# A change to a kernel

A Trainium2 kernel in raw Bass. Each change is traced through the code before it is run; then its result is given, and at the end why.

## The inputs

From the reference program:

~~~python
D_MODEL = 1024
BATCH = 1
SEQ = 128
DEPTH = 2
DEC_BATCH = 1
DEC_SEQ = 512
PAST_LEN = 128
GRID_W = 64
H_A = 4
DK_A = 128
DV_A = 128
CONV_K = 3
CHUNK = 64
H_B = 4
DQK_B = 64
DV_B = 2 * DQK_B
H_C = 8
NOPE_C = 128
ROPE_C = 64
V_C = 128
Q_LORA = 384
KV_LORA = 256
D_FF = 2816
N_EXPERTS = 8
TOP_K = 2
D_FF_EXPERT = 1408
ROPE_BASE = 10000.0
Q_BLOCK = 128
EPS = 1e-6
EVEN_IN_SIZES = (H_A * DK_A, H_A * DK_A, H_A * DV_A, H_A * DV_A, H_A, H_A, H_A, H_A,
                 H_B * 2 * DQK_B, H_B * 2 * DQK_B, H_B * DV_B)
EVEN_IN = sum(EVEN_IN_SIZES)
ODD_IN = Q_LORA + KV_LORA + ROPE_C
kernel_name = 'hybrid_deltanet_diffattn_mla_dit_step'
f32 = jnp.float32
~~~

The reference program's inputs, by name, type and shape:

~~~text
x_prompt: float32 [1, 128, 1024]
x_sample: float32 [1, 512, 1024]
state_delta: float32 [1, 1, 2, 4, 128, 128]
cache_diff_k: float32 [1, 1, 4, 128, 128]
cache_diff_v: float32 [1, 1, 4, 128, 128]
cache_mla_ckv: float32 [1, 1, 128, 256]
cache_mla_krope: float32 [1, 1, 128, 64]
c: float32 [1, 1024]
c_ctx: float32 [1024]
mod_w: float32 [2, 1024, 6144]
mod_b: float32 [2, 6144]
norm_mix: float32 [2, 1024]
norm_ffn: float32 [2, 1024]
final_norm: float32 [1024]
ev_w_in: float32 [1, 1024, 3600]
ev_conv_w: float32 [1, 3, 1536]
ev_a_log: float32 [1, 2, 4]
ev_dt_bias: float32 [1, 2, 4]
ev_onorm: float32 [1, 128]
ev_lambda: float32 [1, 4, 64]
ev_subln: float32 [1, 128]
ev_w_out: float32 [1, 1024, 1024]
ffn_w_gu: float32 [1, 1024, 5632]
ffn_w_down: float32 [1, 2816, 1024]
od_w_in: float32 [1, 1024, 704]
od_q_norm: float32 [1, 384]
od_kv_norm: float32 [1, 256]
od_w_uq: float32 [1, 384, 1536]
od_w_ukv: float32 [1, 256, 2048]
od_w_out: float32 [1, 1024, 1024]
moe_router: float32 [1, 1024, 8]
moe_w_gu: float32 [1, 8, 1024, 2816]
moe_w_down: float32 [1, 8, 1408, 1024]
~~~

## The kernel

This version passes the check below. Parts that the changes do not touch are left out, as marked.

~~~python
from contextlib import ExitStack
import numpy as np
import concourse.bass as bass
from concourse import mybir
ALU = mybir.AluOpType
ACT = mybir.ActivationFunctionType
AX = mybir.AxisListType
F32 = mybir.dt.float32
U32 = mybir.dt.uint32
P = 128
D = 1024
KD = D // P
SEQ, DEC_SEQ, PAST = 128, 512, 128
T = SEQ + DEC_SEQ
NT = T // P
HT = T // 2
TK = T + PAST
SEGS = ((0, SEQ, 0), (SEQ, T, 1))
H = 4
HC = 8
ROPE = 64
FC = 2816 // P
NE = 8
EC = 1408 // P
WS = 5
WB = 2048
LEVELS = 7
NEG = -30000.0
EPS = 1e-6
LAM_INIT = 0.8 - 0.6
LK = 11
C_ID, C_ONE, C_TRI, C_NEG, C_LVL, C_ROT = 0, 128, 256, 512, 768, 768 + LEVELS * 256
C_IOTA = C_ROT + 128
C_EPS = C_IOTA + 8
C_COLS = C_EPS + 1
S_NORM, S_MODB, S_CONV = 0, 40, 136
S_ONORM, S_SUBLN, S_QN, S_KVN, S_DTB, S_ALOG, S_C = 172, 173, 174, 177, 179, 187, 195
S_COLS = S_C + 16
class Ring:
    def __init__(self, slots):
        self.slots, self.used, self.stages = slots, [0] * slots, {}
    def plan(self, stage, each, turns=1):
        per = [(each - s + self.slots - 1) // self.slots for s in range(self.slots)]
        self.stages[stage] = (list(self.used), per, each, turns)
        self.used = [u + turns * p for u, p in zip(self.used, per)]
    def use(self, stage, j, turn=0):
        before, per, _, _ = self.stages[stage]
        s = j % self.slots
        return s, turn * per[s] + before[s] + j // self.slots
class Steps:
    def __init__(self, eng, sem):
        self.eng, self.sem, self.n, self.off = eng, sem, 0, 0
    def did(self, ins):
        ins.then_inc(self.sem, 1)
        self.n += 1
    def sync(self):
        self.eng.wait_ge(self.sem, self.n + self.off)
    def then(self, ins):
        self.did(ins)
        self.sync()
    def loop(self, turn, each):
        self.start, self.off = self.n, turn * each
    def end(self, each, turns):
        assert self.n - self.start == each, (self.n - self.start, each)
        self.n, self.off = self.start + each * turns, 0
def spread(ap, axis, n):
    v = ap.unsqueeze(axis)
    shape = list(v.shape)
    shape[axis] = n
    return v.broadcast_to(shape)
def attention_items(heads):
    return [(h, t) for h in range(heads) for t in range(NT)]
def attention_plan(heads, streams):
    items = attention_items(heads)
    plan = []
    for i in range(len(items) + 2):
        if i < len(items):
            plan += [("scores", i, s) for s in range(streams)]
        if 1 <= i <= len(items):
            plan.append(("turn", i - 1, 0))
        if i >= 2:
            plan.append(("values", i - 2, 0))
    return plan
def program(nc, I, O):
    with ExitStack() as ctx:
        def sb(name, shape, dt=F32):
            return ctx.enter_context(nc.sbuf_tensor(name, shape, dt))
        def sem(name):
            return ctx.enter_context(nc.semaphore(name))
        wring = sb("wring", [P, WS, WB])
        xT = sb("xT", [P, KD * T])
        hT = sb("hT", [P, KD, T])
        tmp = sb("tmp", [P, KD * T])
        arena = sb("arena", [P, 25600])
        cst = sb("cst", [P, C_COLS])
        cossin = sb("cossin", [P, 2, DEC_SEQ])
        wsm = sb("wsm", [P, S_COLS])
# ... lines 98 to 105 left out
        gates_sb = sb("gates_sb", [P, 5 * 16])
        dsm = sb("dsm", [P, 7, 2, NT, H])
        att = sb("att", [P, 16])
        osd = sb("osd", [P, NT * H])
        ps = ctx.enter_context(nc.psum_tensor("ps", [P, 4, 1024], F32))
        def pair(slot, n=HT):
            return ps[:, slot, :].rearrange("p (b n) -> p b n", b=2)[:, :, 0:n]
        ident, ones = cst[:, C_ID:C_ID + P], cst[:, C_ONE:C_ONE + P]
        tri = [cst[:, C_TRI + d * P:C_TRI + (d + 1) * P] for d in range(2)]
        rot = cst[:, C_ROT:C_ROT + P]
        iota8 = cst[:, C_IOTA:C_IOTA + 8]
        eps = cst[:, C_EPS:C_EPS + 1]
        cos, sin = cossin[:, 0, :], cossin[:, 1, :]
        def chunks(base, n, width):
            return arena[:, base:base + n * width].rearrange("p (n w) -> p n w", n=n)
        xc = xT[:, :].rearrange("p (k t) -> p k t", k=KD)
# ... lines 122 to 130 left out
        dE, dM, dC, dD, dT1 = (tmp[:, i * 1024:(i + 1) * 1024] for i in range(5))
        Sst = [hT[:, :, :].rearrange("p k t -> p (k t)")[:, i * 1024:(i + 1) * 1024] for i in range(2)]
        actT = chunks(0, FC, T)
        yacc = chunks(11 * T, NT, D)
        sg = tmp[:, 0:2 * T].rearrange("p (b t) -> p b t", b=2)
        qn, qr, kn, vC = chunks(0, HC, T), chunks(5120, 4, T), chunks(7680, HC, TK), chunks(13824, NT + 1, 1024)
        krT, ckv, cq = arena[:, 19968:19968 + TK], chunks(20736, 2, TK), chunks(22272, 3, T)
# ... lines 138 to 143 left out
        ps_full = [sem(f"ps_full{s}") for s in range(4)]
        ps_free = [sem(f"ps_free{s}") for s in range(4)]
# ... lines 146 to 156 left out
            sem(n) for n in ("gb_ready", "e_in", "e_out", "c_ready", "dt_ready"))
        s_zero, r_ready, vd_ready = sem("s_zero"), sem("r_ready"), sem("vd_ready")
        os_ready, od_ready, on_ready = sem("os_ready"), sem("od_ready"), sem("on_ready")
        top_ready, top_exp, yacc_zero = sem("top_ready"), sem("top_exp"), sem("yacc_zero")
        kv_out, state_out, mla_out, y_out = (sem(n) for n in ("kv_out", "state_out", "mla_out", "y_out"))
        R = Ring(4)
        plan_b, plan_c = attention_plan(H, 2), attention_plan(HC, 1)
        rope_order = [("P", 0)] + [x for c in range(1, 8) for x in (("P", c), ("R", c - 1))] + [("R", 7)]
        uq_order = [("P", 0)] + [x for c in range(1, 4) for x in (("P", c), ("R", c - 1))] + [("R", 3)]
        DL = 4 + 3 * (LEVELS - 1) - 1
        SCAN = [(0, 0), (1, 4), (2, 3), (3, 2), (4, 1)]
        for stage, each, turns in (
                ("lam", 2, 1), ("mod", 2, 12), ("norm0", 1, 1), ("qkv", 12, 1), ("z", 4, 1), ("gat", 1, 1),
                ("qk", 16, 1), ("vb", NT, 1), ("l2", 8, 1), ("att0", len(plan_b), 1), ("obn", H, 1),
                ("cum", 1, 1), ("tri", DL * NT, 1), ("scan", 5 * NT, 1), ("onrm", NT, 1), ("eo", 4, 2),
                ("norm1", 1, 1), ("fgu", 2 * EC, 2), ("fdn", 2, 4),
                ("norm2", 1, 1), ("oi", 7, 1), ("mlan", 2, 1), ("uqn", HC, 1), ("uqr", 8, 1), ("kn", HC, 1),
                ("vv", NT + 1, 1), ("att1", len(plan_c), 1), ("oo", 4, 2),
                ("norm3", 1, 1), ("rt", 1, 1), ("moe", 2 * EC + 6, NE), ("yt", KD, 1), ("norm4", 1, 1)):
            R.plan(stage, each, turns)
        def take(stage, j, turn=0):
            s, n = R.use(stage, j, turn)
            if not (isinstance(n, int) and n == 0):
                nc.tensor.wait_ge(ps_free[s], n)
            return s
        def full(eng, stage, j, turn=0):
            s, n = R.use(stage, j, turn)
            eng.wait_ge(ps_full[s], n + 1)
            return s
        def done(eng, stage, j, turn=0):
            s, n = R.use(stage, j, turn)
            eng.wait_ge(ps_free[s], n + 1)
        W = Ring(WS)
        loads = {
# ... lines 191 to 203 left out
            "vv": (I["w_ukv"][1:2], WB, 1, 1, lambda j: ("vv", NT)),
            "oo": (I["w_oo"], WB, 2, 2, lambda j: ("oo", 2 * j + 1)),
            "rt": (I["w_rt"], 64, 1, 1, lambda j: ("rt", 0)),
            "moe": (None, WB, EC + 6, NE, lambda j: ("moe", 2 * j + 1 if j < EC else 2 * EC + 3 * ((j - EC) // 3) + 2)),
        }
        history = [[] for _ in range(WS)]
        for stage, (_, _, each, turns, _) in loads.items():
            W.plan(stage, each, turns)
            for turn in range(turns):
                for j in range(each):
                    history[j % WS].append((stage, j, turn))
        def block(stage, j, turn=0):
            s, n = W.use(stage, j, turn)
            nc.tensor.wait_ge(w_full[s], 16 * (n + 1))
            return wring[:, s, :]
        def load(sync, stage, j, turn=0):
            dram, size, each, _, _ = loads[stage]
            s, n = W.use(stage, j, turn)
            if isinstance(turn, int):
                held = history[s][n - 1] if n else None
            elif j >= WS:
                held = (stage, j - WS, turn)
            else:
                held = (stage, max(i for i in range(each) if i % WS == s), turn - 1)
            if held:
                pstage, pj = loads[held[0]][4](held[1])
                full(sync, pstage, pj, held[2])
            if stage == "moe":
                if j < EC:
                    src = I["w_mgu"][bass.ds(turn * EC + j, 1), :, :]
                else:
                    half, part = (j - EC) // 3, (j - EC) % 3
                    size = 4 * 512 if part < 2 else 3 * 512
                    src = I["w_mdn"][bass.ds(turn * 2 + half, 1), :, part * WB:part * WB + size]
            else:
                src = dram[bass.ds(turn * each + j, 1), :, 0:size]
            sync.dma_start(wring[:, s, 0:size], src.rearrange("a p n -> p (a n)")).then_inc(w_full[s], 16)
        def load_stage(sync, stage):
            each, turns = loads[stage][2:4]
            ahead = min(WS, each)
            for j in range(ahead):
                load(sync, stage, j, 0)
            if turns > 1:
                with sync.Fori(0, turns - 1) as turn:
                    for j in range(ahead, each):
                        load(sync, stage, j, turn)
                    for j in range(ahead):
                        load(sync, stage, j, turn + 1)
            for j in range(ahead, each):
                load(sync, stage, j, turns - 1)
        def mm(out, lhsT, rhs, first, last):
            return nc.tensor.matmul(out, lhsT, rhs, start=first, stop=last)
        def pe_linear(stage, j, turn, weights, source, n=HT):
            s = take(stage, j, turn)
            out = pair(s, n)
            nk = len(weights)
            for half in range(2):
                for k in range(nk):
                    last = mm(out[:, half, :], weights[k], source(k, half * n, half * n + n), k == 0, k == nk - 1)
            last.then_inc(ps_full[s], 1)
            return s
        def from_h(k, a, b):
            return hT[:, k, a:b]
        def cols(w, nk, width, c):
            return [w[:, k * width + c * P:k * width + (c + 1) * P] for k in range(nk)]
        def pe_lam():
# ... lines 270 to 306 left out
        def act_norm(act, n, x_done):
            x_done(act)
            for k in range(KD):
                nc.scalar.activation(tc[:, k, :], xc[:, k, :], ACT.Square).then_inc(sq_ready, 1)
            s = full(act, f"norm{n}", 0)
            nc.scalar.activation(std[:, :].rearrange("p (b n) -> p b n", b=2), pair(s), ACT.Sqrt,
                                 bias=eps, scale=1.0 / D).then_inc(ps_free[s], 1)
            if n < 4:
                m = (0, 3, 6, 9)[n]
                if n == 0:
                    act.wait_ge(modA_ready, 1)
                for k in range(KD):
                    act.wait_ge(hs_ready, 8 * n + k + 1)
                    for a, b, c in SEGS:
                        last = nc.scalar.activation(hT[:, k, a:b], hT[:, k, a:b], ACT.Identity,
                                                    bias=modcol[:, m * 16 + 2 * k + c:m * 16 + 2 * k + c + 1])
                    last.then_inc(h_ready, 1)
# ... lines 324 to 331 left out
        def dve_norm(dve, st, n):
            done(dve, f"norm{n}", 0)
            st.then(nc.vector.reciprocal(std[:, :], std[:, :]))
            if n == 0:
                dve.wait_ge(modA_ready, 1)
            for k in range(KD):
                for a, b, c in (SEGS if n < 4 else ((0, T, 0),)):
                    A = modA[:, n, k, c:c + 1] if n < 4 else wsm[:, S_NORM + 32 + k:S_NORM + 33 + k]
                    last = nc.vector.scalar_tensor_tensor(hT[:, k, a:b], xc[:, k, a:b], A, std[:, a:b],
                                                          ALU.mult, ALU.mult)
                last.then_inc(hs_ready, 1)
# ... lines 343 to 441 left out
        def dve_rope(st, raw_in, dst, s, prompt=True):
# ... lines 443 to 514 left out
                        done(nc.tensor, stage, at[("turn", i, 0)])
# ... lines 516 to 582 left out
        TR = {n: i for i, n in enumerate(["tok", "gram", "grow", "C0"])}
# ... lines 584 to 645 left out
                    done(nc.tensor, "tri", prod(t, "C0" if lv == 1 else ("X", lv - 1)))
# ... lines 647 to 651 left out
                    done(nc.tensor, "tri", prod(t, ("T1", lv)))
                    if lv > 1:
                        done(nc.tensor, "tri", prod(t, ("XT", lv - 1)))
# ... lines 655 to 734 left out
        def pe_scan():
            nc.tensor.wait_ge(s_zero, 1)
            nc.tensor.wait_ge(state_in, 16)
            done(nc.tensor, "tri", prod(NT - 1, ("XT", LEVELS - 1)))
            for i, tiles in enumerate(SCAN):
                S = Sst[min(i, 1)]
# ... lines 741 to 768 left out
        def dve_scan(dve, st):
            dve.wait_ge(decay_out, 1)
            seen = set()
            for i, tiles in enumerate(SCAN):
                S = Sst[min(i, 1)]
# ... lines 774 to 840 left out
        def dve_residual(dve, stage, each, turns, gate):
            with dve.Fori(0, turns) as turn:
                for j in range(each):
                    s = full(dve, stage, j, turn)
                    c = turn * each + j
                    for a, b, at, grp in ((0, SEQ, 0, 0), (SEQ, HT, SEQ, 1), (HT, T, 512, 1)):
                        xs = xT[:, bass.ds(c * T + a, b - a)]
                        last = nc.vector.scalar_tensor_tensor(xs, ps[:, s, at:at + b - a],
                                                              modcol[:, bass.ds(c * 2 + (gate * 16 + grp), 1)], xs,
                                                              ALU.mult, ALU.add)
                    last.then_inc(ps_free[s], 1)
# ... lines 852 to 864 left out
        def act_gate(act, stage, j, turn):
            if j >= 2:
                done(act, stage, 2 * (j - 2) + 1, turn)
            else:
                done(act, stage, 2 * (EC - 1 - j) + 1, turn - 1)
            s = full(act, stage, 2 * j, turn)
            nc.scalar.activation(sg[:, j % 2, :].rearrange("p (b n) -> p b n", b=2), pair(s), ACT.Silu
                                 ).then_inc(ps_free[s], 1)
        def dve_up(dve, stage, j, turn, out):
            done(dve, stage, 2 * j, turn)
            s = full(dve, stage, 2 * j + 1, turn)
            nc.vector.tensor_tensor(out.rearrange("p (b n) -> p b n", b=2),
                                    sg[:, j % 2, :].rearrange("p (b n) -> p b n", b=2), pair(s), ALU.mult
                                    ).then_inc(ps_free[s], 1)
# ... lines 879 to 953 left out
            for t in range(NT + 1):
                s = full(dve, "vv", t)
                nc.vector.tensor_copy(vC[:, t, :], ps[:, s, :]).then_inc(ps_free[s], 1)
        rt = gates_sb[:, 0:NT * NE].rearrange("p (t e) -> p t e", e=NE)
        top = tmp[:, 2 * T:2 * T + NT * 8].rearrange("p (t e) -> p t e", e=8)
        topi = tmp[:, 2 * T + 64:2 * T + 64 + NT * 8].bitcast(U32).rearrange("p (t e) -> p t e", e=8)
        topf = tmp[:, 2 * T + 128:2 * T + 128 + NT * 8].rearrange("p (t e) -> p t e", e=8)
        tw = tmp[:, 2 * T + 192:2 * T + 192 + 3 * NT].rearrange("p (i t) -> p i t", i=3)
        oh = tmp[:, 2 * T + 256:2 * T + 256 + NT * NE].rearrange("p (t e) -> p t e", e=NE)
        def pe_router():
            nc.tensor.wait_ge(h_ready, 32)
            w, s = block("rt", 0), take("rt", 0)
            for t in range(NT):
                for k in range(KD):
                    last = mm(ps[:, s, t * NE:(t + 1) * NE], hT[:, k, t * P:(t + 1) * P], w[:, k * NE:(k + 1) * NE],
                              k == 0, k == KD - 1)
            last.then_inc(ps_full[s], 1)
        def dve_router(dve, st):
            nc.vector.memset(yacc, 0.0).then_inc(yacc_zero, 1)
            s = full(dve, "rt", 0)
            nc.vector.tensor_copy(gates_sb[:, 0:NT * NE], ps[:, s, 0:NT * NE]).then_inc(ps_free[s], 1)
            done(dve, "rt", 0)
            for t in range(NT):
                last = nc.vector.max(top[:, t, :], rt[:, t, :])
            st.then(last)
            for t in range(NT):
                st.then(nc.vector.max_index(topi[:, t, :], top[:, t, :], rt[:, t, :]))
            nc.vector.tensor_copy(topf, topi)
            nc.vector.tensor_tensor(tw[:, 0, :], top[:, :, 1], top[:, :, 0], ALU.subtract).then_inc(top_ready, 1)
            dve.wait_ge(top_exp, 1)
            st.then(nc.vector.tensor_scalar(tw[:, 1, :], tw[:, 0, :], 1.0, None, ALU.add))
            st.then(nc.vector.reciprocal(tw[:, 1, :], tw[:, 1, :]))
            st.then(nc.vector.tensor_tensor(tw[:, 2, :], tw[:, 0, :], tw[:, 1, :], ALU.mult))
            for t in range(NT):
                nc.vector.tensor_scalar(rt[:, t, :], iota8, topf[:, t, 0:1], tw[:, 1, t:t + 1], ALU.is_equal, ALU.mult)
                last = nc.vector.tensor_scalar(oh[:, t, :], iota8, topf[:, t, 1:2], tw[:, 2, t:t + 1],
                                               ALU.is_equal, ALU.mult)
            st.then(last)
            st.then(nc.vector.tensor_tensor(rt, rt, oh, ALU.add))
        def pe_moe():
            with nc.tensor.Fori(0, NE) as e:
                for j in range(EC):
                    w = block("moe", j, e)
                    for u in range(2):
                        pe_linear("moe", 2 * j + u, e, cols(w, KD, 256, u), from_h)
                done(nc.tensor, "moe", 2 * EC - 1, e)
                for half in range(2):
                    w = [block("moe", EC + 3 * half + i, e) for i in range(3)]
                    for q, tiles in enumerate(((0, 1), (2, 3), (4,))):
                        j = 2 * EC + 3 * half + q
                        s = take("moe", j, e)
                        for n, t in enumerate(tiles):
                            for k in range(EC):
                                last = mm(ps[:, s, n * 512:(n + 1) * 512], actT[:, k, t * P:(t + 1) * P],
                                          w[k // 4][:, (k % 4) * 512:(k % 4 + 1) * 512], k == 0, k == EC - 1)
                        last.then_inc(ps_full[s], 1)
        def dve_moe(dve):
            dve.wait_ge(yacc_zero, 1)
            with dve.Fori(0, NE) as e:
                for j in range(EC):
                    dve_up(dve, "moe", j, e, actT[:, j, :])
                for half in range(2):
                    for q, tiles in enumerate(((0, 1), (2, 3), (4,))):
                        s = full(dve, "moe", 2 * EC + 3 * half + q, e)
                        for n, t in enumerate(tiles):
                            y = yacc[:, t, half * 512:(half + 1) * 512]
                            last = nc.vector.scalar_tensor_tensor(
                                y, ps[:, s, n * 512:(n + 1) * 512], gates_sb[:, bass.ds(e + t * NE, 1)], y,
                                ALU.mult, ALU.add)
                        last.then_inc(ps_free[s], 1)
        def pe_moe_out():
            done(nc.tensor, "moe", 2 * EC + 5, NE - 1)
            for c in range(KD):
                s = take("yt", c)
                for t in range(NT):
                    last = nc.tensor.transpose(ps[:, s, t * P:(t + 1) * P], yacc[:, t, c * P:(c + 1) * P], ident)
                last.then_inc(ps_full[s], 1)
        def dve_moe_out(dve):
            for c in range(KD):
                s = full(dve, "yt", c)
                for a, b, grp in SEGS:
                    last = nc.vector.scalar_tensor_tensor(xc[:, c, a:b], ps[:, s, a:b],
                                                          modcol[:, 11 * 16 + 2 * c + grp:11 * 16 + 2 * c + grp + 1],
                                                          xc[:, c, a:b], ALU.mult, ALU.add)
                last.then_inc(ps_free[s], 1)
        block_ = ctx.enter_context(nc.Block())
        @block_.sync
        def _(sync):
            sync.dma_start(wsm[:, :], I["wsm"]).then_inc(consts_in, 16)
            sync.dma_start(cst[:, :], I["cst"]).then_inc(consts_in, 16)
            sync.dma_start(lam_in[:, :], I["lam"]).then_inc(consts_in, 16)
            sync.dma_start(cossin[:, :, :], I["cossin"]).then_inc(consts_in, 16)
            for stage in loads:
                load_stage(sync, stage)
                if stage == "mod":
                    sync.dma_start(xT[:, :], I["x"]).then_inc(x_in, 16)
            sync.wait_ge(hs_ready, 8 * 5)
            sync.dma_start(O["y"], hT[:, :, :].rearrange("p k t -> p (k t)")).then_inc(y_out, 16)
            sync.wait_ge(y_out, 16)
        @block_.gpsimd
        def _(pool):
            pool.dma_start(kT[:, :, T:TK], I["ck"]).then_inc(caches_in, 16)
            pool.dma_start(vB[:, NT, :], I["cv"]).then_inc(caches_in, 16)
            done(pool, "qk", 15)
            pool.dma_start(O["dk"], kT[:, :, 0:SEQ]).then_inc(kv_out, 16)
            done(pool, "vb", 0)
            pool.dma_start(O["dv"], vB[:, 0, :]).then_inc(kv_out, 16)
            full(pool, "vb", NT - 1)
            pool.dma_start(Sst[1], I["state"]).then_inc(state_in, 16)
            pool_delta(pool)
            done(pool, "scan", 4)
            pool.dma_start(O["state"], Sst[0]).then_inc(state_out, 16)
            full(pool, "fdn", 1, 3)
            pool.dma_start(ckv[:, :, T:TK], I["cckv"]).then_inc(mla_caches_in, 16)
            pool.dma_start(krT[:, T:TK], I["ckr"]).then_inc(mla_caches_in, 16)
            done(pool, "oi", 6)
            pool.dma_start(O["kr"], krT[0:ROPE, 0:SEQ]).then_inc(mla_out, 16)
            pool.wait_ge(cn_out, 14)
            pool.dma_start(O["ckv"], ckv[:, :, 0:SEQ]).then_inc(mla_out, 16)
            pool.wait_ge(kv_out, 32)
            pool.wait_ge(state_out, 16)
            pool.wait_ge(mla_out, 32)
        @block_.scalar
        def _(act):
            act.wait_ge(consts_in, 16 * 4)
            nc.scalar.activation(csilu[:, :], wsm[:, S_C:S_C + 16], ACT.Silu).then_inc(csilu_ready, 1)
            for i in range(2):
                s = full(act, "lam", i)
                nc.scalar.activation(lam_e[:, i:i + 1], ps[:, s, 0:1], ACT.Exp).then_inc(ps_free[s], 1)
            act_norm(act, 0, lambda a: (a.wait_ge(x_in, 16), full(a, "mod", 1, 11)))
            act_even_in(act)
            act.wait_ge(qkv_ready, 12)
            act_colnorm(act, "l2", l2_groups, 0, [1.0] * 8)
            att0[2](act)
            done(act, "att0", len(plan_b) - 1)
            act.wait_ge(cn_out, 8)
            act_colnorm(act, "obn", obn_groups, 8, [1 / P] * H)
            act_delta(act)
            act_onorm(act)
            act_norm(act, 1, lambda a: done(a, "eo", 3, 1))
            with act.Fori(0, 2) as turn:
                for j in range(EC):
                    act_gate(act, "fgu", j, turn)
            act_norm(act, 2, lambda a: done(a, "fdn", 1, 3))
            act_odd_in(act)
            act_odd_qkv(act)
            att1[2](act)
            act_norm(act, 3, lambda a: done(a, "oo", 3, 1))
            act.wait_ge(top_ready, 1)
            nc.scalar.activation(tw[:, 0, :], tw[:, 0, :], ACT.Exp).then_inc(top_exp, 1)
            with act.Fori(0, NE) as e:
                for j in range(EC):
                    act_gate(act, "moe", j, e)
            act_norm(act, 4, lambda a: done(a, "yt", KD - 1))
        @block_.vector
        def _(dve):
# ... lines 1110 to 1143 left out
            dve_residual(dve, "oo", 4, 2, 8)
            dve_norm(dve, st, 3)
            dve_router(dve, st)
            dve_moe(dve)
            dve_moe_out(dve)
            dve_norm(dve, st, 4)
        @block_.tensor
        def _(pe):
            pe_lam()
            pe_mod()
            pe_norm(0)
            pe_even_in()
            pe_colnorm("l2", l2_groups, 0)
            pe.wait_ge(caches_in, 32)
            att0[0]()
            pe_colnorm("obn", obn_groups, 8)
            pe_delta()
            pe_scan()
            pe_onorm()
            done(pe, "onrm", NT - 1)
            pe.wait_ge(cn_out, 12)
            pe_out("eo")
            pe_norm(1)
            pe_ffn()
            pe_norm(2)
            pe_odd_in()
            pe_odd_qkv()
            done(pe, "vv", NT)
            done(pe, "uqr", 7)
            att1[0]()
            done(pe, "att1", len(plan_c) - 1)
            pe_out("oo")
            pe_norm(3)
            pe_router()
            pe_moe()
            pe_moe_out()
            pe_norm(4)
def kernel(**inputs):
# ... lines 1182 to 1195 left out
    ident = _np.eye(P)
    before = (i[:, None] <= i[None, :]).astype(_np.float64)
# ... lines 1198 to 1208 left out
            rot[b + j, b + 16 + j] = 1.0
    table = _np.concatenate(
        [ident, _np.ones((P, P)), *masks, *[_np.where(m > 0, 0.0, NEG) for m in masks], *levels, rot,
         _np.broadcast_to(_np.arange(8.0), (P, 8)), _np.full((P, 1), EPS)], axis=1).astype(_np.float32)
    half = ROPE // 2
    inv = (_np.float32(10000.0) ** (-_np.arange(0, half, 2, dtype=_np.float32) / _np.float32(half))).astype(_np.float32)
    tokens = _np.arange(DEC_SEQ)
# ... lines 1216 to 1261 left out
    I = {n[3:]: nc.dram_tensor(n, a.shape, F32, kind="ExternalInput").ap() for n, a in arrays.items()}
    O = {n: nc.dram_tensor(f"out_{n}", s, F32, kind="ExternalOutput").ap() for n, s in outs.items()}
# ... lines 1264 to 1275 left out
~~~

## The check

Each version is built for the chip and then run in the instruction-level simulator with its race detector on. The run must end, and the outputs must be finite and agree with the reference within bounds. A version can fail by a data race, a semaphore race, a deadlock, NaN or inf, wrong values, a read of memory that it has not written, or a refusal by the build. The simulator fills memory that was never written with NaN and refuses most reads of bytes that still belong to an earlier tile.

## Change 1, to the kernel above

~~~diff
--- before.py
+++ after.py
@@ -7,6 +7,8 @@
 AX = mybir.AxisListType
 F32 = mybir.dt.float32
 U32 = mybir.dt.uint32
+I32 = mybir.dt.int32
+F32R = mybir.dt.float32r
 P = 128
 D = 1024
 KD = D // P
@@ -28,10 +30,11 @@
 NEG = -30000.0
 EPS = 1e-6
 LAM_INIT = 0.8 - 0.6
+ITEMS = (2 * T + NE * (P - 1)) // P
 LK = 11
 C_ID, C_ONE, C_TRI, C_NEG, C_LVL, C_ROT = 0, 128, 256, 512, 768, 768 + LEVELS * 256
 C_IOTA = C_ROT + 128
-C_EPS = C_IOTA + 8
+C_EPS = C_IOTA + P
 C_COLS = C_EPS + 1
 S_NORM, S_MODB, S_CONV = 0, 40, 136
 S_ONORM, S_SUBLN, S_QN, S_KVN, S_DTB, S_ALOG, S_C = 172, 173, 174, 177, 179, 187, 195
@@ -91,7 +94,10 @@
         xT = sb("xT", [P, KD * T])
         hT = sb("hT", [P, KD, T])
         tmp = sb("tmp", [P, KD * T])
-        arena = sb("arena", [P, 25600])
+        with ExitStack() as mixers:
+            arena = mixers.enter_context(nc.sbuf_tensor("arena", [P, 25600], F32))
+        expf = sb("expf", [P, 8576])
+        expr = sb("expr", [P, 25600 - 8576], F32R)
         cst = sb("cst", [P, C_COLS])
         cossin = sb("cossin", [P, 2, DEC_SEQ])
         wsm = sb("wsm", [P, S_COLS])
@@ -107,13 +113,17 @@
         dsm = sb("dsm", [P, 7, 2, NT, H])
         att = sb("att", [P, 16])
         osd = sb("osd", [P, NT * H])
+        item_expert = sb("item_expert", [1, ITEMS + 1], I32)
+        slot_of = sb("slot_of", [P, 2, NT])
+        tokw = sb("tokw", [P, 2, NT])
+        inw = sb("inw", [P, 3, NT])
         ps = ctx.enter_context(nc.psum_tensor("ps", [P, 4, 1024], F32))
         def pair(slot, n=HT):
             return ps[:, slot, :].rearrange("p (b n) -> p b n", b=2)[:, :, 0:n]
         ident, ones = cst[:, C_ID:C_ID + P], cst[:, C_ONE:C_ONE + P]
         tri = [cst[:, C_TRI + d * P:C_TRI + (d + 1) * P] for d in range(2)]
         rot = cst[:, C_ROT:C_ROT + P]
-        iota8 = cst[:, C_IOTA:C_IOTA + 8]
+        iota = cst[:, C_IOTA:C_IOTA + P]
         eps = cst[:, C_EPS:C_EPS + 1]
         cos, sin = cossin[:, 0, :], cossin[:, 1, :]
         def chunks(base, n, width):
@@ -131,7 +141,13 @@
         dE, dM, dC, dD, dT1 = (tmp[:, i * 1024:(i + 1) * 1024] for i in range(5))
         Sst = [hT[:, :, :].rearrange("p k t -> p (k t)")[:, i * 1024:(i + 1) * 1024] for i in range(2)]
         actT = chunks(0, FC, T)
-        yacc = chunks(11 * T, NT, D)
+        yacc = expf[:, 0:NT * D].rearrange("p (t n) -> p t n", t=NT)
+        xs, xe = expf[:, 5120:6144], expf[:, 6144:7168]
+        actE = expf[:, 7168:8576].rearrange("p (k s) -> p k s", k=EC)
+        hhi, hlo = (expr[:, i * 5120:(i + 1) * 5120].rearrange("p (t n) -> p t n", t=NT) for i in range(2))
+        sel = expr[:, 10240:10880].rearrange("p (t s) -> p t s", t=NT)
+        selT = expr[:, 10880:11520]
+        yhi, ylo = expr[:, 11520:12544], expr[:, 12544:13568]
         sg = tmp[:, 0:2 * T].rearrange("p (b t) -> p b t", b=2)
         qn, qr, kn, vC = chunks(0, HC, T), chunks(5120, 4, T), chunks(7680, HC, TK), chunks(13824, NT + 1, 1024)
         krT, ckv, cq = arena[:, 19968:19968 + TK], chunks(20736, 2, TK), chunks(22272, 3, T)
@@ -157,7 +173,9 @@
             sem(n) for n in ("gb_ready", "e_in", "e_out", "c_ready", "dt_ready"))
         s_zero, r_ready, vd_ready = sem("s_zero"), sem("r_ready"), sem("vd_ready")
         os_ready, od_ready, on_ready = sem("os_ready"), sem("od_ready"), sem("on_ready")
-        top_ready, top_exp, yacc_zero = sem("top_ready"), sem("top_exp"), sem("yacc_zero")
+        top_ready, top_exp, exp_zero = sem("top_ready"), sem("top_exp"), sem("exp_zero")
+        hhi_ready, oh_ready, items_ready, sel_ready, yhi_ready, silu_ready = (
+            sem(n) for n in ("hhi_ready", "oh_ready", "items_ready", "sel_ready", "yhi_ready", "silu_ready"))
         kv_out, state_out, mla_out, y_out = (sem(n) for n in ("kv_out", "state_out", "mla_out", "y_out"))
         R = Ring(4)
         plan_b, plan_c = attention_plan(H, 2), attention_plan(HC, 1)
@@ -165,6 +183,8 @@
         uq_order = [("P", 0)] + [x for c in range(1, 4) for x in (("P", c), ("R", c - 1))] + [("R", 3)]
         DL = 4 + 3 * (LEVELS - 1) - 1
         SCAN = [(0, 0), (1, 4), (2, 3), (3, 2), (4, 1)]
+        ITEM = (["gu0", "gu1"] + [f"sc{t}" for t in range(NT)] + ["turnP"] + [f"gu{j}" for j in range(2, EC)]
+                + ["gather", "dn0", "turnX", "dn1"])
         for stage, each, turns in (
                 ("lam", 2, 1), ("mod", 2, 12), ("norm0", 1, 1), ("qkv", 12, 1), ("z", 4, 1), ("gat", 1, 1),
                 ("qk", 16, 1), ("vb", NT, 1), ("l2", 8, 1), ("att0", len(plan_b), 1), ("obn", H, 1),
@@ -172,7 +192,8 @@
                 ("norm1", 1, 1), ("fgu", 2 * EC, 2), ("fdn", 2, 4),
                 ("norm2", 1, 1), ("oi", 7, 1), ("mlan", 2, 1), ("uqn", HC, 1), ("uqr", 8, 1), ("kn", HC, 1),
                 ("vv", NT + 1, 1), ("att1", len(plan_c), 1), ("oo", 4, 2),
-                ("norm3", 1, 1), ("rt", 1, 1), ("moe", 2 * EC + 6, NE), ("yt", KD, 1), ("norm4", 1, 1)):
+                ("norm3", 1, 1), ("rt", 1, 1), ("ht", NT, 1), ("cnt", 1, 1), ("moe0", 2, 1),
+                ("moe", len(ITEM), ITEMS), ("moe1", NT, 1), ("yt", KD, 1), ("norm4", 1, 1)):
             R.plan(stage, each, turns)
         def take(stage, j, turn=0):
             s, n = R.use(stage, j, turn)
@@ -204,7 +225,7 @@
             "vv": (I["w_ukv"][1:2], WB, 1, 1, lambda j: ("vv", NT)),
             "oo": (I["w_oo"], WB, 2, 2, lambda j: ("oo", 2 * j + 1)),
             "rt": (I["w_rt"], 64, 1, 1, lambda j: ("rt", 0)),
-            "moe": (None, WB, EC + 6, NE, lambda j: ("moe", 2 * j + 1 if j < EC else 2 * EC + 3 * ((j - EC) // 3) + 2)),
+            "moe": (None, WB, EC + 6, ITEMS, lambda j: ("moe", ITEM.index(f"gu{j}" if j < EC else f"dn{(j - EC) // 3}"))),
         }
         history = [[] for _ in range(WS)]
         for stage, (_, _, each, turns, _) in loads.items():
@@ -216,7 +237,7 @@
             s, n = W.use(stage, j, turn)
             nc.tensor.wait_ge(w_full[s], 16 * (n + 1))
             return wring[:, s, :]
-        def load(sync, stage, j, turn=0):
+        def load(sync, stage, j, turn=0, expert=0):
             dram, size, each, _, _ = loads[stage]
             s, n = W.use(stage, j, turn)
             if isinstance(turn, int):
@@ -230,27 +251,36 @@
                 full(sync, pstage, pj, held[2])
             if stage == "moe":
                 if j < EC:
-                    src = I["w_mgu"][bass.ds(turn * EC + j, 1), :, :]
+                    src = I["w_mgu"][bass.ds(expert * EC + j, 1), :, :]
                 else:
                     half, part = (j - EC) // 3, (j - EC) % 3
                     size = 4 * 512 if part < 2 else 3 * 512
-                    src = I["w_mdn"][bass.ds(turn * 2 + half, 1), :, part * WB:part * WB + size]
+                    src = I["w_mdn"][bass.ds(expert * 2 + half, 1), :, part * WB:part * WB + size]
             else:
                 src = dram[bass.ds(turn * each + j, 1), :, 0:size]
             sync.dma_start(wring[:, s, 0:size], src.rearrange("a p n -> p (a n)")).then_inc(w_full[s], 16)
         def load_stage(sync, stage):
             each, turns = loads[stage][2:4]
             ahead = min(WS, each)
+            who = expert_of if stage == "moe" else lambda sync, turn: 0
+            e = who(sync, 0)
             for j in range(ahead):
-                load(sync, stage, j, 0)
+                load(sync, stage, j, 0, e)
             if turns > 1:
                 with sync.Fori(0, turns - 1) as turn:
+                    e = who(sync, turn)
                     for j in range(ahead, each):
-                        load(sync, stage, j, turn)
+                        load(sync, stage, j, turn, e)
+                    e = who(sync, turn + 1)
                     for j in range(ahead):
-                        load(sync, stage, j, turn + 1)
+                        load(sync, stage, j, turn + 1, e)
+            e = who(sync, turns - 1)
             for j in range(ahead, each):
-                load(sync, stage, j, turns - 1)
+                load(sync, stage, j, turns - 1, e)
+        def expert_of(sync, item):
+            if isinstance(item, int) and item == 0:
+                sync.wait_ge(items_ready, 1)
+            return sync.value_load(item_expert[0:1, bass.ds(item, 1)], min_val=0, max_val=NE - 1)
         def mm(out, lhsT, rhs, first, last):
             return nc.tensor.matmul(out, lhsT, rhs, start=first, stop=last)
         def pe_linear(stage, j, turn, weights, source, n=HT):
@@ -954,12 +984,17 @@
             for t in range(NT + 1):
                 s = full(dve, "vv", t)
                 nc.vector.tensor_copy(vC[:, t, :], ps[:, s, :]).then_inc(ps_free[s], 1)
+        def rows8(k, n=NE):
+            return tmp[:, 2 * T + 64 * k:2 * T + 64 * k + NT * n].rearrange("p (t e) -> p t e", e=n)
         rt = gates_sb[:, 0:NT * NE].rearrange("p (t e) -> p t e", e=NE)
-        top = tmp[:, 2 * T:2 * T + NT * 8].rearrange("p (t e) -> p t e", e=8)
-        topi = tmp[:, 2 * T + 64:2 * T + 64 + NT * 8].bitcast(U32).rearrange("p (t e) -> p t e", e=8)
-        topf = tmp[:, 2 * T + 128:2 * T + 128 + NT * 8].rearrange("p (t e) -> p t e", e=8)
-        tw = tmp[:, 2 * T + 192:2 * T + 192 + 3 * NT].rearrange("p (i t) -> p i t", i=3)
-        oh = tmp[:, 2 * T + 256:2 * T + 256 + NT * NE].rearrange("p (t e) -> p t e", e=NE)
+        top, topi, topf, oh1, oh2, oh, pos, prd = (rows8(k) for k in range(8))
+        topi = topi.bitcast(U32)
+        tw = tmp[:, 2 * T + 512:2 * T + 512 + NT]
+        cnt, tiles_e, last_e, first_e = (tmp[:, 2 * T + 528 + 8 * i:2 * T + 536 + 8 * i] for i in range(4))
+        cmp = tmp[:, 2 * T + 576:2 * T + 576 + (ITEMS + 1) * NE].rearrange("p (i e) -> p i e", e=NE)
+        sgE = tmp[:, 0:2 * P].rearrange("p (b s) -> p b s", b=2)
+        sel1 = tmp[:, T:2 * T].rearrange("p (t s) -> p t s", t=NT)
+        whof = tmp[:, 2 * T + 800:2 * T + 800 + ITEMS + 1]
         def pe_router():
             nc.tensor.wait_ge(h_ready, 32)
             w, s = block("rt", 0), take("rt", 0)
@@ -968,8 +1003,24 @@
                     last = mm(ps[:, s, t * NE:(t + 1) * NE], hT[:, k, t * P:(t + 1) * P], w[:, k * NE:(k + 1) * NE],
                               k == 0, k == KD - 1)
             last.then_inc(ps_full[s], 1)
+            for t in range(NT):
+                s = take("ht", t)
+                for k in range(KD):
+                    last = nc.tensor.transpose(ps[:, s, k * P:(k + 1) * P], hT[:, k, t * P:(t + 1) * P], ident)
+                last.then_inc(ps_full[s], 1)
+            nc.tensor.wait_ge(oh_ready, 1)
+            s = take("cnt", 0)
+            for t in range(NT):
+                for u in range(t + 1):
+                    mm(ps[:, s, t * NE:(t + 1) * NE], tri[0] if u == t else ones, oh[:, u, :], u == 0, u == t)
+            for u in range(NT):
+                last = mm(ps[:, s, NT * NE:(NT + 1) * NE], ones, oh[:, u, :], u == 0, u == NT - 1)
+            last.then_inc(ps_full[s], 1)
         def dve_router(dve, st):
-            nc.vector.memset(yacc, 0.0).then_inc(yacc_zero, 1)
+            dve.wait_ge(mla_out, 32)
+            nc.vector.memset(yacc, 0.0)
+            nc.vector.memset(expr[:, 10880:13568].bitcast(F32), 0.0)
+            nc.vector.memset(inw[:, :, :], 0.0).then_inc(exp_zero, 1)
             s = full(dve, "rt", 0)
             nc.vector.tensor_copy(gates_sb[:, 0:NT * NE], ps[:, s, 0:NT * NE]).then_inc(ps_free[s], 1)
             done(dve, "rt", 0)
@@ -979,50 +1030,175 @@
             for t in range(NT):
                 st.then(nc.vector.max_index(topi[:, t, :], top[:, t, :], rt[:, t, :]))
             nc.vector.tensor_copy(topf, topi)
-            nc.vector.tensor_tensor(tw[:, 0, :], top[:, :, 1], top[:, :, 0], ALU.subtract).then_inc(top_ready, 1)
+            nc.vector.tensor_tensor(tw, top[:, :, 1], top[:, :, 0], ALU.subtract).then_inc(top_ready, 1)
+            dve.wait_ge(top_ready, 1)
+            for t in range(NT):
+                for i, o in enumerate((oh1, oh2)):
+                    last = nc.vector.tensor_scalar(o[:, t, :], iota[:, 0:NE], topf[:, t, i:i + 1], None, ALU.is_equal)
+            st.then(last)
+            nc.vector.tensor_tensor(oh, oh1, oh2, ALU.add).then_inc(oh_ready, 1)
             dve.wait_ge(top_exp, 1)
-            st.then(nc.vector.tensor_scalar(tw[:, 1, :], tw[:, 0, :], 1.0, None, ALU.add))
-            st.then(nc.vector.reciprocal(tw[:, 1, :], tw[:, 1, :]))
-            st.then(nc.vector.tensor_tensor(tw[:, 2, :], tw[:, 0, :], tw[:, 1, :], ALU.mult))
-            for t in range(NT):
-                nc.vector.tensor_scalar(rt[:, t, :], iota8, topf[:, t, 0:1], tw[:, 1, t:t + 1], ALU.is_equal, ALU.mult)
-                last = nc.vector.tensor_scalar(oh[:, t, :], iota8, topf[:, t, 1:2], tw[:, 2, t:t + 1],
-                                               ALU.is_equal, ALU.mult)
+            st.then(nc.vector.tensor_scalar(tokw[:, 1, :], tw, 1.0, None, ALU.add))
+            st.then(nc.vector.reciprocal(tokw[:, 0, :], tokw[:, 1, :]))
+            st.then(nc.vector.tensor_tensor(tokw[:, 1, :], tw, tokw[:, 0, :], ALU.mult))
+            for t in range(NT):
+                dve.wait_ge(hhi_ready, t + 1)
+                s, _ = R.use("ht", t)
+                nc.vector.tensor_tensor(hlo[:, t, :], ps[:, s, :], hhi[:, t, :].bitcast(F32), ALU.subtract
+                                        ).then_inc(ps_free[s], 1)
+            s = full(dve, "cnt", 0)
+            nc.vector.tensor_copy(pos, ps[:, s, 0:NT * NE].rearrange("p (t e) -> p t e", e=NE))
+            nc.vector.tensor_copy(cnt, ps[:, s, NT * NE:(NT + 1) * NE]).then_inc(ps_free[s], 1)
+            done(dve, "cnt", 0)
+            st.then(nc.vector.tensor_scalar(tiles_e, cnt, 0.0, None, ALU.is_gt))
+            for m in range(1, NT):
+                st.then(nc.vector.scalar_tensor_tensor(tiles_e, cnt, float(m * P), tiles_e, ALU.is_gt, ALU.add))
+            st.then(nc.vector.tensor_tensor_scan(last_e, ones[:, 0:NE], tiles_e, 0.0, ALU.mult, ALU.add))
+            nc.vector.tensor_tensor(cmp, spread(last_e, 1, ITEMS + 1), spread(iota[:, 0:ITEMS + 1], 2, NE), ALU.is_le)
+            st.then(nc.vector.tensor_tensor(first_e, last_e, tiles_e, ALU.subtract))
+            nc.vector.tensor_reduce(whof, cmp, AX.X, ALU.add)
+            st.then(nc.vector.tensor_scalar(first_e, first_e, float(P), -1.0, ALU.mult, ALU.add))
+            st.then(nc.vector.tensor_scalar(whof, whof, float(NE - 1), None, ALU.min))
+            nc.vector.tensor_copy(item_expert[0:1, :], whof[0:1, :]).then_inc(items_ready, 1)
+            st.then(nc.vector.tensor_tensor(pos, pos, spread(first_e, 1, NT), ALU.add))
+            for i, o in enumerate((oh1, oh2)):
+                st.then(nc.vector.tensor_tensor(prd, pos, o, ALU.mult))
+                st.then(nc.vector.tensor_reduce(slot_of[:, i, :], prd, AX.X, ALU.add))
+            dve_select(st)
+        def dve_select(st):
+            for t in range(NT):
+                last = nc.vector.tensor_scalar(sel1[:, t, :], iota, slot_of[:, 0, t:t + 1], None, ALU.is_equal)
             st.then(last)
-            st.then(nc.vector.tensor_tensor(rt, rt, oh, ALU.add))
+            for t in range(NT):
+                last = nc.vector.scalar_tensor_tensor(sel[:, t, :], iota, slot_of[:, 1, t:t + 1], sel1[:, t, :],
+                                                      ALU.is_equal, ALU.add)
+            last.then_inc(sel_ready, 1)
+        def pe_gather(stage, i, turn, item):
+            nc.tensor.wait_ge(sel_ready, item + 1)
+            s = take(stage, i, turn)
+            for half in range(2):
+                c = slice(half * 512, (half + 1) * 512)
+                for t in range(NT):
+                    for part, x in enumerate((hhi, hlo)):
+                        last = mm(ps[:, s, c], sel[:, t, :], x[:, t, c], t == 0 and part == 0,
+                                  t == NT - 1 and part == 1)
+            last.then_inc(ps_full[s], 1)
+        def pe_turn_rows(stage, i, turn, src):
+            done(nc.tensor, stage, src, turn)
+            s = take(stage, i, turn)
+            for k in range(KD):
+                last = nc.tensor.transpose(ps[:, s, k * P:(k + 1) * P], xs[:, k * P:(k + 1) * P], ident)
+            last.then_inc(ps_full[s], 1)
+        def pe_scatter(stage, base, turn):
+            for t in range(NT):
+                s = take(stage, base + t, turn)
+                for half in range(2):
+                    c = slice(half * 512, (half + 1) * 512)
+                    for part, y in enumerate((yhi, ylo)):
+                        last = mm(ps[:, s, c], selT[:, t * P:(t + 1) * P], y[:, c], part == 0, part == 1)
+                last.then_inc(ps_full[s], 1)
         def pe_moe():
-            with nc.tensor.Fori(0, NE) as e:
+            done(nc.tensor, "ht", NT - 1)
+            nc.tensor.wait_ge(exp_zero, 1)
+            pe_gather("moe0", 0, 0, 0)
+            pe_turn_rows("moe0", 1, 0, 0)
+            done(nc.tensor, "moe0", 1)
+            at = ITEM.index
+            with nc.tensor.Fori(0, ITEMS) as i:
                 for j in range(EC):
-                    w = block("moe", j, e)
+                    if j == 0:
+                        done(nc.tensor, "moe", at("turnX"), i - 1)
+                    if j == 2:
+                        for what in ("dn0", "dn1", "turnP"):
+                            done(nc.tensor, "moe", at(what), i - 1)
+                        pe_scatter("moe", at("sc0"), i)
+                        s = take("moe", at("turnP"), i)
+                        for t in range(NT):
+                            last = nc.tensor.transpose(ps[:, s, t * P:(t + 1) * P], sel[:, t, :].bitcast(F32), ident)
+                        last.then_inc(ps_full[s], 1)
+                    w, s = block("moe", j, i), take("moe", at(f"gu{j}"), i)
                     for u in range(2):
-                        pe_linear("moe", 2 * j + u, e, cols(w, KD, 256, u), from_h)
-                done(nc.tensor, "moe", 2 * EC - 1, e)
+                        for k in range(KD):
+                            last = mm(ps[:, s, u * 512:u * 512 + P], w[:, k * 256 + u * P:k * 256 + (u + 1) * P],
+                                      xe[:, k * P:(k + 1) * P], k == 0, k == KD - 1)
+                    last.then_inc(ps_full[s], 1)
+                pe_gather("moe", at("gather"), i, i + 1)
                 for half in range(2):
-                    w = [block("moe", EC + 3 * half + i, e) for i in range(3)]
-                    for q, tiles in enumerate(((0, 1), (2, 3), (4,))):
-                        j = 2 * EC + 3 * half + q
-                        s = take("moe", j, e)
-                        for n, t in enumerate(tiles):
-                            for k in range(EC):
-                                last = mm(ps[:, s, n * 512:(n + 1) * 512], actT[:, k, t * P:(t + 1) * P],
-                                          w[k // 4][:, (k % 4) * 512:(k % 4 + 1) * 512], k == 0, k == EC - 1)
-                        last.then_inc(ps_full[s], 1)
-        def dve_moe(dve):
-            dve.wait_ge(yacc_zero, 1)
-            with dve.Fori(0, NE) as e:
+                    if half == 0:
+                        done(nc.tensor, "moe", at(f"gu{EC - 1}"), i)
+                    else:
+                        pe_turn_rows("moe", at("turnX"), i, at("gather"))
+                    w = [block("moe", EC + 3 * half + n, i) for n in range(3)]
+                    s = take("moe", at(f"dn{half}"), i)
+                    for k in range(EC):
+                        last = mm(ps[:, s, 0:512], actE[:, k, :], w[k // 4][:, (k % 4) * 512:(k % 4 + 1) * 512],
+                                  k == 0, k == EC - 1)
+                    last.then_inc(ps_full[s], 1)
+            for half in range(2):
+                done(nc.tensor, "moe", at(f"dn{half}"), ITEMS - 1)
+            done(nc.tensor, "moe", at("turnP"), ITEMS - 1)
+            pe_scatter("moe1", 0, 0)
+        def act_moe(act):
+            at = ITEM.index
+            act.wait_ge(mla_out, 32)
+            for t in range(NT):
+                s = full(act, "ht", t)
+                nc.scalar.activation(hhi[:, t, :], ps[:, s, :], ACT.Copy).then_inc(hhi_ready, 1)
+            s = full(act, "moe0", 0)
+            nc.scalar.activation(xs, ps[:, s, :], ACT.Copy).then_inc(ps_free[s], 1)
+            s = full(act, "moe0", 1)
+            nc.scalar.activation(xe, ps[:, s, :], ACT.Copy).then_inc(ps_free[s], 1)
+            with act.Fori(0, ITEMS) as i:
                 for j in range(EC):
-                    dve_up(dve, "moe", j, e, actT[:, j, :])
+                    done(act, "moe", at(f"gu{j - 2 if j >= 2 else EC - 1 - j}"), i if j >= 2 else i - 1)
+                    s = full(act, "moe", at(f"gu{j}"), i)
+                    nc.scalar.activation(sgE[:, j % 2, :], ps[:, s, 0:P], ACT.Silu).then_inc(silu_ready, 1)
+                s = full(act, "moe", at("gather"), i)
+                nc.scalar.activation(xs, ps[:, s, :], ACT.Copy).then_inc(ps_free[s], 1)
+                s = full(act, "moe", at("dn0"), i)
+                nc.scalar.activation(yhi[:, 0:512], ps[:, s, 0:512], ACT.Copy).then_inc(yhi_ready, 1)
+                s = full(act, "moe", at("turnX"), i)
+                nc.scalar.activation(xe, ps[:, s, :], ACT.Copy).then_inc(ps_free[s], 1)
+                s = full(act, "moe", at("dn1"), i)
+                nc.scalar.activation(yhi[:, 512:1024], ps[:, s, 0:512], ACT.Copy).then_inc(yhi_ready, 1)
+        def dve_scattered(stage, j, turn, t):
+            s = full(nc.vector, stage, j, turn)
+            nc.vector.scalar_tensor_tensor(yacc[:, t, :], ps[:, s, :], inw[:, 0, t:t + 1], yacc[:, t, :],
+                                           ALU.mult, ALU.add).then_inc(ps_free[s], 1)
+        def dve_moe(dve, st):
+            at = ITEM.index
+            dve.wait_ge(exp_zero, 1)
+            with dve.Fori(0, ITEMS) as i:
+                st.loop(i, 5)
+                for j in range(EC):
+                    if j == 2:
+                        for t in range(NT):
+                            dve_scattered("moe", at(f"sc{t}"), i, t)
+                        s = full(dve, "moe", at("turnP"), i)
+                        nc.vector.tensor_copy(selT, ps[:, s, 0:T]).then_inc(ps_free[s], 1)
+                        done(dve, "moe", at(f"sc{NT - 1}"), i)
+                        w2 = inw[:, 1:3, :]
+                        st.then(nc.vector.tensor_scalar(w2, slot_of[:, :, :], 0.0, None, ALU.is_ge))
+                        st.then(nc.vector.scalar_tensor_tensor(w2, slot_of[:, :, :], float(P), w2, ALU.is_lt, ALU.mult))
+                        st.then(nc.vector.tensor_tensor(w2, w2, tokw[:, :, :], ALU.mult))
+                        nc.vector.tensor_scalar(slot_of[:, :, :], slot_of[:, :, :], float(-P), None, ALU.add)
+                        st.then(nc.vector.tensor_tensor(inw[:, 0, :], inw[:, 1, :], inw[:, 2, :], ALU.add))
+                        dve_select(st)
+                    dve.wait_ge(silu_ready, i * EC + (j + 1))
+                    s, _ = R.use("moe", at(f"gu{j}"), i)
+                    nc.vector.tensor_tensor(actE[:, j, :], sgE[:, j % 2, :], ps[:, s, 512:512 + P], ALU.mult
+                                            ).then_inc(ps_free[s], 1)
                 for half in range(2):
-                    for q, tiles in enumerate(((0, 1), (2, 3), (4,))):
-                        s = full(dve, "moe", 2 * EC + 3 * half + q, e)
-                        for n, t in enumerate(tiles):
-                            y = yacc[:, t, half * 512:(half + 1) * 512]
-                            last = nc.vector.scalar_tensor_tensor(
-                                y, ps[:, s, n * 512:(n + 1) * 512], gates_sb[:, bass.ds(e + t * NE, 1)], y,
-                                ALU.mult, ALU.add)
-                        last.then_inc(ps_free[s], 1)
+                    dve.wait_ge(yhi_ready, i * 2 + (half + 1))
+                    s, _ = R.use("moe", at(f"dn{half}"), i)
+                    c = slice(half * 512, (half + 1) * 512)
+                    nc.vector.tensor_tensor(ylo[:, c], ps[:, s, 0:512], yhi[:, c].bitcast(F32), ALU.subtract
+                                            ).then_inc(ps_free[s], 1)
+            st.end(5, ITEMS)
+            for t in range(NT):
+                dve_scattered("moe1", t, 0, t)
         def pe_moe_out():
-            done(nc.tensor, "moe", 2 * EC + 5, NE - 1)
+            done(nc.tensor, "moe1", NT - 1)
             for c in range(KD):
                 s = take("yt", c)
                 for t in range(NT):
@@ -1100,10 +1276,8 @@
             att1[2](act)
             act_norm(act, 3, lambda a: done(a, "oo", 3, 1))
             act.wait_ge(top_ready, 1)
-            nc.scalar.activation(tw[:, 0, :], tw[:, 0, :], ACT.Exp).then_inc(top_exp, 1)
-            with act.Fori(0, NE) as e:
-                for j in range(EC):
-                    act_gate(act, "moe", j, e)
+            nc.scalar.activation(tw, tw, ACT.Exp).then_inc(top_exp, 1)
+            act_moe(act)
             act_norm(act, 4, lambda a: done(a, "yt", KD - 1))
         @block_.vector
         def _(dve):
@@ -1144,7 +1318,7 @@
             dve_residual(dve, "oo", 4, 2, 8)
             dve_norm(dve, st, 3)
             dve_router(dve, st)
-            dve_moe(dve)
+            dve_moe(dve, st)
             dve_moe_out(dve)
             dve_norm(dve, st, 4)
         @block_.tensor
@@ -1209,7 +1383,7 @@
             rot[b + j, b + 16 + j] = 1.0
     table = _np.concatenate(
         [ident, _np.ones((P, P)), *masks, *[_np.where(m > 0, 0.0, NEG) for m in masks], *levels, rot,
-         _np.broadcast_to(_np.arange(8.0), (P, 8)), _np.full((P, 1), EPS)], axis=1).astype(_np.float32)
+         _np.broadcast_to(_np.arange(float(P)), (P, P)), _np.full((P, 1), EPS)], axis=1).astype(_np.float32)
     half = ROPE // 2
     inv = (_np.float32(10000.0) ** (-_np.arange(0, half, 2, dtype=_np.float32) / _np.float32(half))).astype(_np.float32)
     tokens = _np.arange(DEC_SEQ)
~~~

### Trace

1. Hunks in order.
 - Constants: I32, F32R and `ITEMS` are added. `iota` widens from 8 to 128 columns, which moves `C_EPS`.
 - SBUF: `arena` closes early, and `expf`/`expr` are allocated after it. `item_expert`, `slot_of`, `tokw` and `inw` are new.
 - Views: `yacc`, xs, xe, actE, hhi, hlo, sel, selT, yhi and ylo.
 - Semaphores: seven new ones, with `yacc_zero` replaced by `exp_zero`.
 - PSUM ring: stages ht, cnt, moe0, moe (ITEM × ITEMS) and moe1.
 - Weight loads: the moe expert comes from a register.
 - Router, selection, gather, scatter, and the ACT, DVE and PE expert loops are rewritten. The host table gains iota columns.

2. Constants. `ITEMS` = (1280 + 8·127)//128 = 2296//128 = 17, and a sum of eight ceilings of counts totalling 1280 cannot exceed that. One expert receives at most 640 tokens. `cnt > 0` plus m = 1..4 gives up to five tiles. The host table has 128 iota columns before EPS, matching `C_EPS = C_IOTA + P`.

3. Space. expf + expr = 8576 + 17024 = 25600 columns, the old arena exactly. Inside expr the last view ends at 13568. The other growth is 480 + 72 + 40 + 40 + 60 = 692 bytes before padding. The allocations in lines 98 to 105 are left out, so the total cannot be formed. The growth is small, but some risk stays.

4. Can the new views overwrite live arena data? expr 10880:13568 is arena 19456:22144, which covers `krT` and part of `ckv` that the pool writes out. `dve.wait_ge(mla_out, 32)` precedes the memsets, and ACT waits for it as well. PE attention reads precede norm3, whose release DVE awaited. hhi (arena 8576:13696) is written after `full(act, "ht", t)`, behind all earlier PE reads. Earlier arena users such as `kT` sit in partly omitted code. MLA views had already replaced much of that range.

5. PSUM ring. ITEM = 2 + 5 + 1 + 9 + 4 = 21 entries, so per turn slot 0 has 6 uses and the others 5. PE issues gu0, gu1, sc0..4, turnP, gu2..gu10, gather, dn0, turnX, dn1, exactly the plan. At i=0 PE's turn −1 waits are: turnX (19, slot 3): −5+4+1 = 0 over `before`; dn0 (18, slot 2): −5+4+1 = 0; dn1 (20, slot 0): −6+5+1 = 0; turnP: −3. Earlier slot uses meet all of them. No value goes negative, because many stages come before.

6. Router start. PE writes five ht slots. The one that reuses a slot needs a release from DVE. DVE releases after `oh_ready` and `top_exp`, neither of which needs cnt. ACT supplies `top_exp` and then hhi, so no cycle exists. `hlo` reads PSUM after `hhi_ready`, so ACT and DVE do not collide in the bank. It has one PSUM tensor input, as the Trainium skill's PSUM page requires.

7. Does a DVE read follow its producer too soon? The skill's VectorE page says the DRAIN does not make this safe. Checks:
 - topf is followed by the subtract and `wait_ge(top_ready, 1)`.
 - oh1/oh2 are closed by `st.then(last)`.
 - cmp comes before the synchronized first_e, and only then the reduce.
 - whof's reduce comes before a synchronized op, and only then the min.
 - The min is synchronized before the integer copy.
 - pos and cnt are closed by `done(dve, "cnt", 0)`.
 - prd is synchronized on both sides.

8. Values. cnt's lhsT tri[0] sums tokens up to and including the current one, if the first mask is `before`; the mask list itself is omitted. Earlier tiles are added through ones. first_e·128 − 1 plus the inclusive rank gives a slot starting at zero. The groups in the count bank run one after another, so each start flag clears bits without erasing finished data. whof counts last_e ≤ i, the expert of item i. Surplus items clamp to expert 7 and select nothing, giving finite zeros.

9. Weights. 17 blocks over five slots give 4,4,3,3,3. Load 16 waits for block 11's reader dn0, and next turn's load 0 waits for block 15's reader dn1. `items_ready` precedes the first value_load, and the indices run 0..16 within 18 cells. dn1 needs block 16, which needs only dn0 full, so this does not deadlock.

10. Loop, i=0. `yhi`, `ylo` and `selT` were zeroed by the memset over 10880:13568, and PE waits for `exp_zero`. The first scatter therefore adds zero with `inw` zero. turnP transposes item 0's sel; DVE copies selT, computes item 0's weights, lowers slot_of by 128 and builds item 1's sel. `sel_ready` was 1 and becomes 2; the gather waits i+2 = 2.
 - At i=8 the gather waits for 10, matched by one router increment plus nine.
 - At i=16 it waits for 18, also matched. moe1 then scatters item 16 with its own weights.

11. Loop buffers.
 - sel is rewritten only after turnP is full, behind the earlier gather.
 - selT is rewritten after the scatters, which precede turnP on PE.
 - xs: `done(gather)` precedes its transpose. xe: turnX of i−1 precedes gu0.
 - yhi and ylo: both dn waits precede the scatter.
 - actE: gu0 full implies the previous dn matmuls completed; the skill says matmuls complete in program order.
 - sgE: ACT waits for gu{j−2}, or gu10/gu9 of the turn before, matching parity.

12. Counts. silu_ready at i=16, j=10 is 16·11+11 = 187, the total. yhi_ready ends at 34. Steps per turn: three weight ops, the inw sum, and one in `dve_select`: five, matching `st.loop(i, 5)`. slot_of's decrement has no wait of its own but precedes the synchronized inw sum, so the select reads it afterwards. yacc's next update follows `done(sc4)`.

13. Could ACT and DVE meet in one bank during gu? ACT reads 0:128 and DVE reads 512:640 in the other bank, after `silu_ready`. The slot is freed only by DVE, after both. dn: DVE follows yhi_ready. No collision.

14. Operands. Gather and scatter pair F32R with F32R; the turnP transpose bitcasts sel to F32 beside an F32 ident. Outputs per matmul are at most 512 columns. Values split into hi plus lo preserve precision through a 0/1 selection. Whether the builder objects to F32R bytes zeroed through an F32 view is not settled by the skill; ACT and DVE otherwise write them as F32R.

15. Tmp views: rows end at 512, tw 517, counters 560, cmp 720, whof 818 past 2T; sgE and sel1 stay below 2T. No overlap. Norm4 begins after yt is released.

16. Weighing: no certain fault found. The riskiest new access is the memset over former krT/ckv, closed by `dve.wait_ge(mla_out, 32)`. Remaining doubts are F32R rules and the unseen SBUF total. The forecast is a pass.

Verdict before the run: it passes the check (chance of passing: 80 in 100).

### Result

The version passed the check.

## Why change 1 passed

A near version read memory that it had not written, or went out of bounds:

~~~text
RuntimeError: Attempt to read data for sbuf tensor cst (id: 13) accessed memory that's potentially conflicting with
  - arena (line 98, 
~~~

From that version to this one:

~~~diff
--- before.py
+++ after.py
@@ -98,5 +98,5 @@
             arena = mixers.enter_context(nc.sbuf_tensor("arena", [P, 25600], F32))
         expf = sb("expf", [P, 8576])
-        expr = sb("expr", [P, 13568], F32R)
+        expr = sb("expr", [P, 25600 - 8576], F32R)
         cst = sb("cst", [P, C_COLS])
         cossin = sb("cossin", [P, 2, DEC_SEQ])
@@ -1018,4 +1018,5 @@
             last.then_inc(ps_full[s], 1)
         def dve_router(dve, st):
+            dve.wait_ge(mla_out, 32)
             nc.vector.memset(yacc, 0.0)
             nc.vector.memset(expr[:, 10880:13568].bitcast(F32), 0.0)
@@ -1140,4 +1141,5 @@
         def act_moe(act):
             at = ITEM.index
+            act.wait_ge(mla_out, 32)
             for t in range(NT):
                 s = full(act, "ht", t)
~~~

The riskiest point is storage reuse. `mixers` closes at once, so `arena`'s bytes are free again while the MLA views still use them. `expf` and `expr` take 8576 + 17024 = 25600 columns, exactly the old `arena`, so `cst` starts beyond it. This is kept by `expr = sb("expr", [P, 25600 - 8576], F32R)`, although its last view ends at 13568.

The near version declared 13568. That gave 22144 columns and left 3456 of `arena`'s free. `cst`, 2817 columns, was allocated next. If it was placed straight after, it covered arena columns 22144 to 24961. The message names `cst` and `arena` as conflicting. `cq`, columns 22272 to 24192, lies in that range, and so do `qkraw` and `raw`, which are written before it, so constants loaded at the start would be overwritten (likely; not run on a chip). The message shows that the simulator refuses a read of one tensor where its bytes may conflict with another tensor's. Overlap alone is not refused: `expf` and `expr` lie on `arena`'s old bytes in the version that passed, and are used there only after the `arena` views are finished with.

The other two lines order reuse after the pool's output DMAs. The DVE memset covers arena columns 19456 to 22144, which include `krT` and most of `ckv`, so `dve.wait_ge(mla_out, 32)` is needed. ACT's first write, `hhi`, covers 8576 to 13696 and misses both. The near run stopped on `cst`, so no run shows what omitting these waits does.

The trace in hindsight. Steps 3 and 4 decided it. Step 3 found that the two tensors fill "the old arena exactly", but did not say that the unused tail of `expr` keeps `cst` out of live arena bytes. Step 4 closed the DMA reuse with `mla_out`. Step 15 is false in "rows end at 512": the eighth row view ends at 64·7 + 40 = 488, and 512 is where `tw` starts. The conclusion of no overlap stands. The pass settles, for the build and simulator, the SBUF total of step 3 and the F32R doubt of step 14. Steps 3, 4 and 8 leaned on omitted lines for the space total, earlier arena users and the mask order.

To carry over. When a tensor is released early and its bytes are re-let to new ones, check that the new tensors cover the whole old extent before any long-lived tensor is allocated, and that DMAs still reading the old views are awaited before the first overwrite.
